# A change to a kernel

A Trainium2 kernel in Tile. Each change is traced through the code before it is run; then its result is given, and at the end why.

## The inputs

From the reference program:

~~~python
D_MODEL = 1024
BATCH = 1
SEQ = 256
DEPTH = 4
CHUNK = 64
N_MIXERS = 3
N_RET = (DEPTH + 2) // 3
N_CONV = (DEPTH + 1) // 3
N_SB = DEPTH // 3
RET_HEADS = 4
RET_DK = D_MODEL // RET_HEADS
RET_DV = 2 * D_MODEL // RET_HEADS
ROPE_BASE = 10000.0
CONV_WIDTH = 31
SB_HEADS = 16
SB_DH = D_MODEL // SB_HEADS
SB_BLOCK = 128
D_FF = 4 * D_MODEL
EPS = 1e-6
kernel_name = "hybrid_ret_conv_stickbreak_trunk"
_drawn_inputs = setup_inputs
def setup_inputs(seed: int = 0) -> dict:
    key = jax.random.key(seed)
    ks = iter(jax.random.split(key, 32))
    f32 = jnp.float32
    def nrm(shape, scale):
        return jax.random.normal(next(ks), shape, f32) * scale
    def gain(shape):
        return 1.0 + 0.02 * jax.random.normal(next(ks), shape, f32)
    D = D_MODEL
    return {
        "x": jax.random.normal(next(ks), (BATCH, SEQ, D), f32),
        "norm_mix": gain((DEPTH, D)),
        "norm_ffn": gain((DEPTH, D)),
        "ret_w_in": nrm((N_RET, D, 6 * D), D ** -0.5),
        "ret_q_norm": gain((N_RET, RET_DK)),
        "ret_k_norm": gain((N_RET, RET_DK)),
        "ret_gn_w": gain((N_RET, 2 * D)),
        "ret_gn_b": nrm((N_RET, 2 * D), 0.01),
        "ret_w_out": nrm((N_RET, 2 * D, D), (2 * D) ** -0.5),
        "conv_pw1_w": nrm((N_CONV, D, 2 * D), D ** -0.5),
        "conv_pw1_b": nrm((N_CONV, 2 * D), 0.01),
        "conv_dw_w": nrm((N_CONV, CONV_WIDTH, D), CONV_WIDTH ** -0.5),
        "conv_dw_b": nrm((N_CONV, D), 0.01),
        "conv_ln_w": gain((N_CONV, D)),
        "conv_ln_b": nrm((N_CONV, D), 0.01),
        "conv_pw2_w": nrm((N_CONV, D, D), D ** -0.5),
        "conv_pw2_b": nrm((N_CONV, D), 0.01),
        "sb_w_in": nrm((N_SB, D, 3 * D), D ** -0.5),
        "sb_q_norm": gain((N_SB, SB_DH)),
        "sb_k_norm": gain((N_SB, SB_DH)),
        "sb_w_out": nrm((N_SB, D, D), D ** -0.5),
        "ffn_w1": nrm((DEPTH, D, D_FF), D ** -0.5),
        "ffn_w2": nrm((DEPTH, D_FF, D), D_FF ** -0.5),
        "final_norm": gain((D,)),
    }
def setup_inputs(seed=0):
    import zlib
    import numpy as np
    out = dict(_drawn_inputs(seed))
    spreads = {}
    factors = {'ret_q_norm': 3.941,
     'ret_k_norm': 3.81,
     'ret_gn_w': 3.886,
     'ret_gn_b': 7.832,
     'conv_pw1_b': 8.0,
     'conv_dw_b': 5.859,
     'conv_ln_w': 5.426,
     'conv_ln_b': 8.0,
     'conv_pw2_b': 7.444,
     'sb_q_norm': 28.374,
     'sb_k_norm': 27.884,
     'final_norm': 8.431}
    for name, (base, spread) in spreads.items():
        noise = np.random.default_rng([zlib.crc32(name.encode()), seed]).standard_normal(out[name].shape)
        drawn = base * np.exp(spread * noise) if base else spread * noise
        out[name] = __import__('jax').numpy.asarray(drawn.astype(out[name].dtype))
    for name, factor in factors.items():
        out[name] = (out[name] * factor).astype(out[name].dtype)
    return out
~~~

## The kernel

This version passes the check below. Parts that the changes do not touch are left out, as marked.

~~~python
import numpy as np
from contextlib import ExitStack
import concourse.bass as bass
import concourse.tile as tile
from concourse import mybir
from concourse._compat import with_exitstack
F32 = mybir.dt.float32
F32R = mybir.dt.float32r
I32 = mybir.dt.int32
AF = mybir.ActivationFunctionType
ALU = mybir.AluOpType
AX = mybir.AxisListType
P = 128
D = 1024
S = 256
DFF = 4096
DEPTH = 4
NM = 3
RH = 4
DK = 256
DV = 512
CH = 64
CW = 31
SH = 16
DH = 64
EPS = 1e-6
DST = 6
SB_ORDER = (
    "p00 p01 r p02 p03 p10 n0 p11 p12 p13 t0 p20 n1 l0 s0 p21 w02 p22 p23 n2 w00 t1 p30 l1 p31 p32 s1"
    " w01 w12 p33 w10 t2 w11 v00 n3 l2 s2 v01 w22 v02 v03 t3 w20 v10 l3 v11 s3 w32 w21 v12 v13 w31 w30"
    " m0 m1",
    "m2 m3",
)
PET = (2, 3, 4, 5, 6, 7)
DVT = (0, 1)
NG = 8
HW = S + NG - 1
HL = S + CW
RAWW = 8 * HW
MANUAL = {mybir.EngineType.DVE, mybir.EngineType.PE, mybir.EngineType.Pool, mybir.EngineType.Activation}
NEG = -1e30
def _b_pair(name, l, c0, nkb):
    return [(name, l, "b", kb, c0) for kb in range(nkb)]
def _plan():
    u = []
    for i in range(DEPTH):
        kind, j = i % NM, i // NM
        if kind == 0:
            for h in range(RH):
                if i == h == 0:
                    u += [("ret_w_in", j, "qk", kb, 0) for kb in range(4)]
                    continue
                u += _b_pair("ret_w_in", j, h * DK, 2)
# ... lines 54 to 83 left out
PLAN = _plan()
NUNIT = len(PLAN)
UPC = 2
NCHUNK = NUNIT // UPC
# ... lines 88 to 98 left out
        o.reshape(P, nk, nc_)[...] = blk.reshape(nk, P, nc_).transpose(1, 0, 2)
    return out
def _param_cols():
    off, cols = 0, {}
    def add(key, n):
        nonlocal off
        cols[key] = off
        off += n
    add("norm_mix", DEPTH * 8)
# ... lines 108 to 114 left out
    add("pw1b", 16)
    add("dww", len(DVT) * CW)
    add("dwp", len(PET) * NG * 4)
    add("dwb", 8)
    add("lnw", 8)
# ... lines 120 to 125 left out
PCOL, NPCOL = _param_cols()
NP0 = 2 * DEPTH * 8
def _pack_params(inp):
    out = np.zeros((P, NPCOL), np.float32)
    def put(key, vec):
        v = vec.reshape(-1, P).T
        out[:, PCOL[key] : PCOL[key] + v.shape[1]] = v
    put("norm_mix", inp["norm_mix"])
    put("norm_ffn", inp["norm_ffn"])
# ... lines 135 to 141 left out
    dw = inp["conv_dw_w"][0]
    for i, t in enumerate(DVT):
        out[:, PCOL["dww"] + i * CW : PCOL["dww"] + (i + 1) * CW] = dw[:, t * P : (t + 1) * P].T
    for i, t in enumerate(PET):
        for g in range(NG):
            for s in range(4):
                if g + s:
                    v = dw[g + NG * s - 1, t * P : (t + 1) * P].reshape(4, 32).T
                    o = PCOL["dwp"] + (i * NG + g) * 4
                    out[32 * s : 32 * s + 32, o : o + 4] = v
    put("dwb", inp["conv_dw_b"][0])
# ... lines 153 to 160 left out
def _const_cols():
    off, cols = 0, {}
    for key, n in [
        ("id", P), ("neg", P), ("U", P), ("m1", P), ("sc", 4), ("o32", 32), ("id32", 32), ("sel", 4),
        ("cos", S), ("sin", S), ("D", RH * 384),
    ]:
        cols[key] = off
        off += n
    return cols, off
CCOL, NCCOL = _const_cols()
def _consts():
    out = np.zeros((P, NCCOL), np.float32)
    def put(key, a):
        out[:, CCOL[key] : CCOL[key] + a.shape[1]] = a
    r = np.arange(P)
# ... lines 176 to 180 left out
    put("id32", np.tile(np.eye(32), (4, 1)))
    put("sel", (r[:, None] // 32 == np.arange(4)[None, :]) / 32)
    put("sc", np.tile(np.array([[1 / 1024, 1 / 512, 1 / 256, 1 / 128]]), (P, 1)))
# ... lines 184 to 189 left out
    key, tok = t[:, None], t[None, :]
    same = key // CH == tok // CH
# ... lines 192 to 196 left out
    return out
def v3(ap, a, b):
    return ap.rearrange("p (a b) -> p a b", a=a, b=b)
class Trunk:
    def __init__(self, ctx, tc, xT, w, prm, cst, out):
        self.tc, self.nc = tc, tc.nc
        self.w_d, self.out_d, self.x_d = w, out, xT
        pool = lambda name, bufs, **k: ctx.enter_context(tc.tile_pool(name=name, bufs=bufs, **k))
        self.cp = pool("cp", 1)
        self.raw = pool("raw", 3)
# ... lines 207 to 212 left out
        self.prp = pool("prp", 3)
# ... lines 214 to 220 left out
        self.prm0 = self.cp.tile([P, NP0], F32, name="prm0", tag="prm0")
        self.prm = self.cp.tile([P, NPCOL - NP0], F32, name="prm", tag="prm")
        self.cst = self.cp.tile([P, NCCOL], F32, name="cst", tag="cst")
        self.rawt = self.raw.tile([P, RAWW], F32, name="raw0", tag="raw")
        self.raw1 = self.raw.tile([P, RAWW], F32, name="raw1", tag="raw")
        self.ones = self.cp.tile([P, 512], mybir.dt.bfloat16, name="ones", tag="ones")
# ... lines 227 to 229 left out
        for p in range(4):
            t = self.cp.tile([P, 512], F32, name=f"x{p}", tag=f"x{p}")
# ... lines 232 to 242 left out
    def warm(self, n):
        ps = self.mis()
        for _ in range(n):
            self.tc.keep_in_program_order(
                self.nc.tensor.matmul(ps, self.ones[:, :P], self.ones, start=True, stop=True, skip_group_check=True)
            )
    def nm(self, s):
        self.n += 1
        return f"{s}_{self.n}"
    def c(self, key, n, o=0):
        return self.cst[:, CCOL[key] + o : CCOL[key] + o + n]
    def p(self, key, o=0, n=1):
        a = PCOL[key] + o
        return self.prm0[:, a : a + n] if a < NP0 else self.prm[:, a - NP0 : a - NP0 + n]
    def sc(self, k):
        return self.c("sc", 1, {1024: 0, 512: 1, 256: 2, 128: 3}[k])
    def acc(self):
        return self.acc_p.tile([P, 512], F32, name=self.nm("acc"), tag="acc")
    def mis(self):
        return self.mis_p.tile([P, 512], F32, name=self.nm("mis"), tag="mis")
    def bigt(self, dt=F32):
        return self.big.tile([P, 512], dt, name=self.nm("big"), tag="big")
    def tmp(self, n=512, dt=F32):
        return self.t2.tile([P, 512], dt, name=self.nm("t2"), tag="t2")[:, :n]
    def col(self, n, tag):
        return self.colp.tile([P, n], F32, name=self.nm(tag), tag=tag)
    def unit(self, key):
        nc = self.nc
        assert PLAN[self.un] == key, (PLAN[self.un], key)
        o = self.un % UPC
        if o == 0 and self.un:
            self.rawt = self.raw1
            if self.un > UPC:
                self.rawt = self.raw.tile([P, RAWW], F32, name=self.nm("raw"), tag="raw")
                n = 1024 if self.un < 4 * UPC else UPC * 1024
                for o in range(0, UPC * 1024, n):
                    nc.sync.dma_start(self.rawt[:, o : o + n], self.w_d[self.un // UPC][:, o : o + n])
            i = self.un // UPC - DST
            if 0 <= i < RH:
                n = CCOL["D"] + i * 384
                self.tc.keep_in_program_order(nc.sync.dma_start(self.cst[:, n : n + 384], self.cst_d[:, n : n + 384]))
        o = self.un % UPC
        src = self.rawt[:, o * 1024 : (o + 1) * 1024]
        hi = self.wp.tile([P, 1024], F32R, name=self.nm("wh"), tag="wh")
        lo = self.wp.tile([P, 1024], F32R, name=self.nm("wl"), tag="wl")
        n = 512 if self.un < 2 * UPC else 1024
        for i in range(0, 1024, n):
            s = slice(i, i + n)
            nc.scalar.copy(hi[:, s], src[:, s])
            nc.vector.tensor_sub(lo[:, s], src[:, s], hi[:, s])
        self.un += 1
        return hi, lo
    def unit_raw(self, key, tiles):
        assert PLAN[self.un] == key, (PLAN[self.un], key)
        o = self.un % UPC * 1024
        for t in tiles:
            self.nc.sync.dma_start(t, self.w_d[self.un // UPC][:, o : o + 512])
            o += 512
        self.un += 1
        return tiles
    def table(self, name):
        self.tc.keep_in_program_order(self.nc.scalar.preload_act_table_set(name))
    def split(self, src, eng="act"):
        nc = self.nc
        o = self.bigt(F32R)
        (nc.scalar.copy if eng == "act" else nc.vector.tensor_copy)(o[:, :S], src)
        nc.vector.tensor_sub(o[:, S:], src, o[:, :S])
        return o
# ... lines 311 to 325 left out
    def colsum(self, dst, src, sc, start=True, stop=True):
        return self.nc.tensor.matmul(dst, src, sc, start=start, stop=stop, skip_group_check=True)
    def bcast(self, cols, tag, bufs=2):
        nc = self.nc
        ps = self.mis()
        for t in range(2):
            nc.tensor.matmul(
                ps[:, t * P : (t + 1) * P], cols[:, t : t + 1].to_broadcast([P, P]), self.id, start=True, stop=True
            )
        b = self.bc.tile([P, S], F32, name=self.nm(tag), tag=tag, bufs=bufs)
        nc.scalar.copy(b, ps[:, :S])
        return b
    def bcast_1(self, c, tag):
        nc = self.nc
        ps = self.mis()
        nc.tensor.matmul(ps[:, :P], c.to_broadcast([P, P]), self.id, start=True, stop=True)
        b = self.bc.tile([P, P], F32, name=self.nm(tag), tag=tag, bufs=1)
        nc.scalar.copy(b, ps[:, :P])
        return b
    def b2(self, b):
        return b.unsqueeze(1).to_broadcast([P, 2, S])
    def norm_begin(self):
        self.z = [None] * 8
        self.sq = None
    def norm_pair(self, p, wkey, wo, sq=True):
        nc = self.nc
        x = self.x[p]
        if wkey is not None:
            for j in range(2):
                s = slice(j * S, (j + 1) * S)
                wc = self.p(wkey, wo + 2 * p + j)
                z = self.zp.tile([P, 512], F32R, name=self.nm("z"), tag=f"z{2 * p + j}")
# ... lines 358 to 364 left out
    def norm_sq(self, p):
        nc = self.nc
        q = self.tmp()
        nc.scalar.activation(out=q, in_=self.x[p], func=AF.Square)
        if self.sq is None:
            self.sq = q
        else:
            a = self.tmp()
            (nc.vector if p == 3 and self.quick else nc.gpsimd).tensor_add(a, self.sq, q)
            self.sq = a
    def norm_r(self, halves=True):
        nc = self.nc
        sq, n = self.sq, 2
# ... lines 378 to 380 left out
        ps = self.mis()
# ... lines 382 to 389 left out
    def zs(self, k):
        return self.z[k]
    def mm_b(self, ps, w, acts, k0, first, last, before=None):
        nc = self.nc
        wh, wl = v3(w[0], 4, 256), v3(w[1], 4, 256)
        for kk in range(4):
            if before is not None:
                before(kk)
            a = acts(k0 + kk)
            ah, al = a[:, :S], a[:, S:]
            for m in range(2):
                o = ps[:, m * S : (m + 1) * S]
                cs = slice(m * P, (m + 1) * P)
                st = first and kk == 0 and m == 0
                en = last and kk == 3
                kw = dict(skip_group_check=True)
                nc.tensor.matmul(o, wh[:, kk, cs], ah, start=st, stop=False, **kw)
                nc.tensor.matmul(o, wh[:, kk, cs], al, start=False, stop=False, **kw)
                nc.tensor.matmul(o, wl[:, kk, cs], ah, start=False, stop=en, **kw)
    def mm_n(self, ps, w, acts, k0, first, last, ms):
        nc = self.nc
        wh, wl = v3(w[0], 4, 256), v3(w[1], 4, 256)
        kw = dict(skip_group_check=True)
        for kk in range(4):
            a = acts(k0 + kk)
            for m in ms:
                o = ps[m][:, :S]
                cs = slice(m * P, (m + 1) * P)
                nc.tensor.matmul(o, wh[:, kk, cs], a[:, :S], start=first and kk == 0, stop=False, **kw)
                nc.tensor.matmul(o, wh[:, kk, cs], a[:, S:], start=False, stop=False, **kw)
                nc.tensor.matmul(o, wl[:, kk, cs], a[:, :S], start=False, stop=last and kk == 3, **kw)
    def mm_w(self, ps, w, acts, k0, first, last):
        nc = self.nc
        wh, wl = v3(w[0], 4, 256), v3(w[1], 4, 256)
        kw = dict(skip_group_check=True)
        for kk in range(4):
            a = acts(k0 + kk)
            for m in range(2):
                cs = slice(m * P, (m + 1) * P)
                nc.tensor.matmul(ps[m], wh[:, kk, cs], a, start=first and kk == 0, stop=False, **kw)
                nc.tensor.matmul(ps[m][:, :S], wl[:, kk, cs], a[:, :S], start=False, stop=last and kk == 3, **kw)
    def pair_b(self, name, l, c0, acts, nkb=2):
        ps = self.acc()
        for kb in range(nkb):
            w = self.unit((name, l, "b", kb, c0))
            self.mm_b(ps, w, acts, kb * 4, kb == 0, kb == nkb - 1)
        return ps
    def pair_w(self, name, l, c0, acts, nkb=2):
        nc = self.nc
        ps = [self.acc(), self.acc()]
        for kb in range(nkb):
            w = self.unit((name, l, "b", kb, c0))
            self.mm_w(ps, w, acts, kb * 4, kb == 0, kb == nkb - 1)
        return self.sum_w(ps)
    def sum_w(self, ps):
        nc = self.nc
        o = self.tmp()
        for m in range(2):
            s = slice(m * S, (m + 1) * S)
            nc.scalar.copy(o[:, s], ps[m][:, S:])
            nc.vector.tensor_add(o[:, s], ps[m][:, :S], o[:, s])
        return o
    def pairs_qk(self, name, l, c0):
        nc = self.nc
        ps = [[self.acc(), self.acc()], [self.mis(), self.mis()]]
        kw = dict(skip_group_check=True)
# ... lines 456 to 467 left out
    def res_pairs(self, name, l, acts, nkb, group, evac, before=None):
        for g in range(4 // group):
            ps = [self.acc() for _ in range(group)]
            for kb in range(nkb):
                if before is not None:
                    before(kb)
                for p in range(group):
                    w = self.unit((name, l, "b", kb, (g * group + p) * 256))
                    self.mm_b(ps[p], w, acts, kb * 4, kb == 0, kb == nkb - 1)
                    if kb == nkb - 1:
                        evac(g * group + p, ps[p])
# ... lines 479 to 539 left out
    def final_sum(self, q, m):
        for t in range(2):
            self.tc.keep_in_program_order(self.colsum(
                self.fst[:, t : t + 1], q[:, m * S + t * P : m * S + (t + 1) * P], self.sc(1024), False, m == 1
            ))
    def turn(self, p, xw, js=(0, 1), ts=(1, 0)):
        nc = self.nc
        for j in js:
            for t in ts:
                c = (p % 2) * S + j * P
                self.tc.keep_in_program_order(
                    nc.tensor.transpose(self.rows[t][:, c : c + P], xw[:, j * S + t * P : j * S + (t + 1) * P], self.id)
                )
# ... lines 553 to 555 left out
        ps = [self.acc(), self.acc()]
# ... lines 557 to 600 left out
    def retention(self, j, nxt):
# ... lines 602 to 669 left out
        for h in range(RH):
# ... lines 671 to 675 left out
            for t in range(2):
# ... lines 677 to 684 left out
                else:
# ... lines 686 to 689 left out
                    vt += [vh, vl]
            v.append(vt)
            ps = self.mis()
            for e in range(2):
                s = e * S
                nc.tensor.matmul(ps[:, :S], k[h][:, s : s + P], q[h][:, s : s + S], start=e == 0, stop=e == 1)
            for e in range(2):
# ... lines 697 to 699 left out
                )
            a = self.tmp(S), self.bigt()[:, :P]
            for t, (c0, c1) in enumerate(((0, S), (S, S + P))):
                nc.vector.scalar_tensor_tensor(
                    out=a[t], in0=ps[:, c0:c1], scalar=ck[:, t * 4 + h : t * 4 + h + 1],
                    in1=self.c("D", c1 - c0, h * 384 + c0), op0=ALU.mult, op1=ALU.mult,
                )
            A.append((self.split(a[0]), a[1]))
        y = []
        for h in range(RH):
            yb = [self.mis(), self.mis()]
            for d in range(4):
                o = yb[d // 2][:, (d % 2) * S : (d % 2 + 1) * S]
                ds = slice(d * P, (d + 1) * P)
                (vh, vl, v1), (a0, a1) = v[h], A[h]
                kw = dict(skip_group_check=True)
# ... lines 716 to 720 left out
            for e in range(2):
                s = self.tmp()
                nc.scalar.activation(out=s, in_=yb[e], func=AF.Square)
                sq.append(s)
            ss = self.tmp()
            nc.gpsimd.tensor_add(ss, sq[0], sq[1])
            sh = self.tmp(S)
            nc.gpsimd.tensor_add(sh, ss[:, :S], ss[:, S:])
            vr = self.mis()
            for t in range(2):
                self.colsum(vr[:, t : t + 1], sh[:, t * P : (t + 1) * P], self.sc(512))
            m = self.col(2, "vm2")
            fh = v3(fq, 2, 4)[:, :, h]
            nc.vector.tensor_mul(m, vr[:, :2], v3(fq2, 2, 4)[:, :, h])
            nc.vector.tensor_scalar(out=m, in0=m, scalar1=EPS, scalar2=None, op0=ALU.add)
            rs = self.rsqrt(m, 2, "v")
            G = self.col(2, "G")
            nc.vector.tensor_mul(G, rs, fh)
            sg = []
            for p in range(2):
                ps = self.pair_b("ret_w_in", j, 4 * D + h * DV + p * 256, self.zs)
                t = self.tmp()
                nc.vector.tensor_mul(v3(t, 2, S), v3(ps, 2, S), self.b2(rb))
                s = self.bigt()
                nc.scalar.activation(out=s, in_=t, func=AF.Silu)
                sg.append(s)
                if p == 0:
                    Gb = self.bcast(G, "Gb")
            for e in range(2):
                u = self.tmp()
                nc.vector.tensor_mul(v3(u, 2, S), v3(yb[e], 2, S), self.b2(Gb))
                a = self.tmp()
                for f in range(2):
                    cc = h * 4 + e * 2 + f
                    s = slice(f * S, (f + 1) * S)
                    nc.scalar.activation(
                        out=a[:, s], in_=u[:, s], func=AF.Identity,
                        scale=self.p(("gw", j), cc), bias=self.p(("gb", j), cc),
                    )
                pr = self.tmp()
                nc.vector.tensor_mul(pr, a, sg[e])
                y += [self.split(pr[:, :S], "dve"), self.split(pr[:, S:], "dve")]
        self.out_proj("ret_w_out", j, y, 4, 2, nxt)
    def out_begin(self, nxt, bias=None):
        nc = self.nc
        self.norm_begin()
        def evac(p, ps):
            x = self.x[p]
            if bias is None:
                nc.vector.tensor_add(x, ps, x)
            else:
                for f in range(2):
                    s = slice(f * S, (f + 1) * S)
                    nc.vector.scalar_tensor_tensor(
                        out=x[:, s], in0=ps[:, s], scalar=self.p(bias, 2 * p + f), in1=x[:, s],
                        op0=ALU.add, op1=ALU.add,
                    )
            self.norm_pair(p, *nxt)
        return evac
    def out_proj(self, name, l, y, nkb, group, nxt, bias=None, before=None):
        self.res_pairs(name, l, lambda k: y[k], nkb, group, self.out_begin(nxt, bias), before)
    def mm_a(self, ps, w, kb):
        nc = self.nc
        wh, wl = v3(w[0], 2, 512), v3(w[1], 2, 512)
        for kk in range(2):
            k = kb * 2 + kk
            z = self.zs(k)
            zh, zl = z[:, :S], z[:, S:]
            for t in range(2):
                s = slice(t * P, (t + 1) * P)
                nc.tensor.matmul(ps[t], zh[:, s], wh[:, kk], start=k == 0, stop=False, skip_group_check=True)
                nc.tensor.matmul(ps[t], zh[:, s], wl[:, kk], start=False, stop=False, skip_group_check=True)
                nc.tensor.matmul(ps[t], zl[:, s], wh[:, kk], start=False, stop=k == 7, skip_group_check=True)
    def conv(self, j, nxt):
        nc = self.nc
        self.table("sigmoid_and_others")
        hc = []
        rb = None
        strip, h4 = {}, {}
        for i, d in enumerate(PET):
            strip[d] = []
            for b in range(NG // 4):
                o = self.bigt()
                nc.gpsimd.tensor_mul(
                    v3(o, 16, 32), self.c("id32", 32).unsqueeze(1).to_broadcast([P, 16, 32]),
                    self.p("dwp", (i * NG + b * 4) * 4, 16).unsqueeze(2).to_broadcast([P, 16, 32]),
                )
                strip[d].append(o)
        def spread(d):
            rows = self.dram.tile([2, 4, 32, HL], F32, name=self.nm("hd"), tag="hd")
            for i in range(2):
                nc.sync.dma_start(rows[i].rearrange("j c u -> (j c) u"), hc[d + i][:, :HL])
            t = self.raw.tile([P, RAWW], F32, name=self.nm("raw"), tag="raw")
            for s in range(4):
                nc.sync.dma_start(
                    v3(t[32 * s : 32 * s + 32], 8, HW),
                    rows.rearrange("i j c u -> c (i j) u")[:, :, NG * s : NG * s + HW],
                )
            for i in range(2):
                h4[d + i] = t[:, i * 4 * HW : (i + 1) * 4 * HW]
        def gate_in(p, pg):
            u, sg = self.tmp(), self.tmp()
            nc.vector.tensor_mul(v3(u, 2, S), v3(pg, 2, S), self.b2(rb))
            for f in range(2):
                s = slice(f * S, (f + 1) * S)
                nc.scalar.activation(out=sg[:, s], in_=u[:, s], func=AF.Sigmoid, bias=self.p("pw1b", 8 + 2 * p + f))
            return sg
        def glu(p, pa, sg):
            va = self.tmp()
            nc.vector.tensor_mul(v3(va, 2, S), v3(pa, 2, S), self.b2(rb))
            for f in range(2):
                s = slice(f * S, (f + 1) * S)
                o = self.bigt()
                nc.gpsimd.memset(o[:, :CW], 0.0)
                nc.vector.scalar_tensor_tensor(
                    out=o[:, CW : CW + S], in0=va[:, s], scalar=self.p("pw1b", 2 * p + f), in1=sg[:, s],
                    op0=ALU.add, op1=ALU.mult,
                )
                hc.append(o)
        with self.tc.manual_schedule(engines={mybir.EngineType.PE, mybir.EngineType.DVE}):
            w = [self.unit(("conv_pw1_w", j, "b", kb, c)) for c in (D, 0) for kb in range(2)]
            pg, pa = self.acc(), self.acc()
            self.mm_b(pg, w[0], self.zs, 0, True, False)
            self.mm_b(pg, w[1], self.zs, 4, False, True, lambda kk: self.norm_r(False) if kk == 3 else None)
            self.mm_b(pa, w[2], self.zs, 0, True, False)
            rb = self.bcast(self.r, "rb")
            sg = gate_in(0, pg)
            self.mm_b(pa, w[3], self.zs, 4, False, True)
            glu(0, pa, sg)
        for p in range(1, 4):
            pg = self.pair_b("conv_pw1_w", j, D + p * 256, self.zs)
            pa = self.pair_b("conv_pw1_w", j, p * 256, self.zs)
            if p == 3:
                spread(2)
                spread(4)
            glu(p, pa, gate_in(p, pg))
        spread(6)
        self.table("silu_and_others")
        tap = lambda t, w: hc[t][:, w + 1 : w + 1 + S]
        wc = lambda t, w: self.p("dww", DVT.index(t) * CW + w)
        db = lambda t: self.p("dwb", t)
        kw = dict(skip_group_check=True)
        cc = [self.bigt() for _ in range(8)]
        halves = lambda t: (t()[:, :S], t()[:, :S])
        r0, r1 = halves(self.mis), halves(self.bigt)
        pb, pbs = {}, [self.acc() for _ in range(4)]
        for i, d in enumerate(PET):
            pb[d] = pbs[i % 4][:, (i // 4) * S : (i // 4 + 1) * S]
        def tap_dve(t, w, a, first=False, bias=False):
            if bias:
                nc.vector.tensor_scalar(
                    out=a, in0=tap(t, w), scalar1=wc(t, w), scalar2=db(t), op0=ALU.mult, op1=ALU.add
                )
            elif first:
                nc.vector.tensor_scalar(out=a, in0=tap(t, w), scalar1=wc(t, w), scalar2=None, op0=ALU.mult)
            else:
                nc.vector.scalar_tensor_tensor(out=a, in0=tap(t, w), scalar=wc(t, w), in1=a, op0=ALU.mult, op1=ALU.add)
        def tap_pool(t, w, a, first=False, bias=False):
            pr = a if first else self.prp.tile([P, S], F32, name=self.nm("pr"), tag="pr")
            if bias:
                nc.scalar.activation(out=pr, in_=tap(t, w), func=AF.Identity, scale=wc(t, w), bias=db(t))
            else:
                nc.scalar.activation(out=pr, in_=tap(t, w), func=AF.Copy, scale=wc(t, w))
            if not first:
                nc.gpsimd.tensor_add(a, a, pr)
        def hs(h, o=0):
            return slice(o + h * P, o + (h + 1) * P)
        def taps_pe(d, h, gs=range(NG)):
            for g, j in ((g, j) for g in gs for j in range(4)):
                nc.tensor.matmul(
                    pb[d][32 * j : 32 * j + 32, hs(h)],
                    strip[d][g // 4][:, ((g % 4) * 4 + j) * 32 : ((g % 4) * 4 + j + 1) * 32],
                    h4[d][:, hs(h, j * HW + g)], start=g == 0, stop=g == NG - 1, **kw,
                )
        L = {}
        def square(d, *h):
            s = hs(h[0]) if h else slice(0, S)
            nc.scalar.activation(out=cc[d][:, S:][:, s], in_=cc[d][:, s], func=AF.Square)
        def stats(h, *ds):
            if ("st", h) not in L:
                L["st", h] = self.mis()
            for d in ds:
                o = 32 * (d % 4)
                nc.tensor.matmul(
                    L["st", h][o : o + 32, :S], self.c("o32", 32), v3(cc[d], 2, S)[:, :, hs(h)],
                    start=d < 4, stop=d + 4 > (7 if h == 0 else 6), **kw,
                )
        def stats_out(h):
            L["sm", h] = self.tmp(S)
            nc.scalar.copy(L["sm", h], L["st", h][:, :S])
            L["sc", h] = self.mis()
        def cols(h, src, sc, first=False, last=False):
            for e in range(2):
                self.colsum(L["sc", h][:, e : e + 1], src[e], self.sc(sc), first and e == 0, last)
        def cols_st(h, last):
            cols(h, [L["sm", h][:, hs(e)] for e in range(2)], 128, first=True, last=last)
        def cols_tile(h, d, last):
            cols(h, [cc[d][:, hs(h, e * S)] for e in range(2)], 1024, last=last)
        def mean_in(h):
            L["mc", h] = self.col(1, "lnc")
            nc.vector.tensor_copy(L["mc", h], L["sc", h][:, :1])
        def mean_out(h):
            L["mb", h] = self.bcast_1(L["mc", h], f"lnb{h}")
        def scale_in(h):
            mc, m2, m = L["mc", h], self.col(1, "lnm2"), self.col(1, "lnm")
            nc.vector.tensor_mul(m2, mc, mc)
            nc.vector.scalar_tensor_tensor(
                out=m, in0=L["sc", h][:, 1:2], scalar=EPS, in1=m2, op0=ALU.add, op1=ALU.subtract
            )
            L["rs", h] = self.rsqrt(m, 1, "v")
        def scale_out(h):
            L["rb", h] = self.bcast_1(L["rs", h], f"lnr{h}")
        def sum_1():
            nc.gpsimd.tensor_add(cc[1][:, :S], r1[0], r1[1])
        def shift_a():
            L["ps"] = self.mis()
            for t in range(2):
                self.colsum(L["ps"][:, t : t + 1], cc[1][:, t * P : (t + 1) * P], self.sc(128))
        def shift_b():
            s0 = self.col(2, "lns")
            nc.vector.tensor_copy(s0, L["ps"][:, :2])
            L["s"] = self.bcast(s0, "Gb")
        def shift_c():
            nc.gpsimd.tensor_sub(cc[1][:, :S], cc[1][:, :S], L["s"])
        def fin(d, a, b):
            c = cc[d][:, :S]
            nc.vector.tensor_sub(c, a, L["s"])
            nc.vector.tensor_add(c, c, b)
        def fin_pe(h, *ds):
            for d in ds:
                nc.vector.scalar_tensor_tensor(
                    out=cc[d][:, hs(h)], in0=pb[d][:, hs(h)], scalar=db(d), in1=L["s"][:, hs(h)],
                    op0=ALU.add, op1=ALU.subtract,
                )
                square(d, h)
        y = {}
        def swish_mean(h, *ds):
            for d in ds:
                c = cc[d][:, hs(h)]
                nc.vector.tensor_sub(c, c, L["mb", h])
        def swish(h, *ds):
            def begin(d):
                c = cc[d][:, hs(h)]
                nc.vector.tensor_mul(c, c, L["rb", h])
                ak = dict(in_=c, func=AF.Silu, scale=self.p("lnw", d), bias=self.p("lnb", d))
                if d >= 4:
                    if d not in y:
                        y[d] = self.bigt(F32R)
                    nc.scalar.activation(out=y[d][:, hs(h)], **ak)
                nc.scalar.activation(out=c, **ak)
            def end(d):
                if d >= 4:
                    nc.vector.tensor_sub(y[d][:, hs(h, S)], cc[d][:, hs(h)], y[d][:, hs(h)])
            begin(ds[0])
            for d, e in zip(ds, ds[1:] + (None,)):
                if e is not None:
                    begin(e)
                end(d)
        def mm_h(p, kks, h):
            for kk in kks:
                w = v3(W[p][kk // 2], 2, 256)
                for m in range(2):
                    nc.tensor.matmul(
                        ps[p][:, m * S : (m + 1) * S][:, hs(h)], w[:, kk % 2, m * P : (m + 1) * P], cc[kk][:, hs(h)],
                        start=kk == m == h == 0, stop=False, **kw,
                    )
        key = lambda kb, p: ("conv_pw2_w", j, "b", kb, p * 256)
        with self.tc.manual_schedule(engines=MANUAL):
            for w in range(CW):
                tap_pool(1, w, r1[w % 2], w < 2, w == 0)
                tap_dve(0, w, r0[w % 2], w < 2, w == 0)
            sum_1()
            W = [self.unit_raw(key(0, p), [(self.tmp if p < 2 else self.bigt)() for _ in range(2)]) for p in range(4)]
            taps_pe(2, 0)
            shift_a()
            taps_pe(3, 0)
            shift_b()
            shift_c()
            square(1)
            taps_pe(4, 0)
            fin_pe(0, 2, 3, 4)
            fin(0, *r0)
            square(0)
            taps_pe(5, 0)
            fin_pe(0, 5)
            taps_pe(6, 0)
            fin_pe(0, 6)
            stats(0, 0, 1, 2, 3)
            taps_pe(7, 0)
            fin_pe(0, 7)
            taps_pe(2, 1)
            stats(0, 4, 5, 6, 7)
            stats_out(0)
            taps_pe(3, 1, range(4))
            cols_st(0, True)
            mean_in(0)
            taps_pe(3, 1, range(4, NG))
            mean_out(0)
            scale_in(0)
            swish_mean(0, 0, 1, 2, 3)
            taps_pe(4, 1)
            scale_out(0)
            fin_pe(1, 2, 3)
            taps_pe(5, 1)
            swish(0, 0, 1, 2, 3)
            fin_pe(1, 4)
            stats(1, 0, 1, 2, 3)
            taps_pe(6, 1)
            fin_pe(1, 5)
            swish_mean(0, 4, 5, 6, 7)
            fin_pe(1, 6)
            taps_pe(7, 1, range(4))
            stats(1, 4, 5, 6)
            stats_out(1)
            taps_pe(7, 1, range(4, NG))
            fin_pe(1, 7)
            ps = [self.acc() for _ in range(4)]
            mm_h(0, range(2), 0)
            cols_st(1, False)
            mm_h(0, range(2, 3), 0)
            cols_tile(1, 7, True)
            mean_in(1)
            mm_h(0, range(3, 4), 0)
            mm_h(1, range(2), 0)
            mean_out(1)
            scale_in(1)
            swish_mean(1, 0, 1, 2, 3)
            mm_h(1, range(2, 4), 0)
            mm_h(2, range(3), 0)
            scale_out(1)
            mm_h(2, range(3, 4), 0)
            mm_h(3, range(4), 0)
            swish(1, 0, 1, 2, 3)
            for p in range(4):
                mm_h(p, range(4), 1)
            swish_mean(1, 4, 5, 6, 7)
            swish(0, 4, 5, 6, 7)
            swish(1, 4, 5, 6, 7)
        evac = self.out_begin(nxt, "pw2b")
        for p in range(4):
            self.mm_b(ps[p], self.unit(key(1, p)), lambda k: y[k], 4, False, True)
            evac(p, ps[p])
    def stick(self, j, nxt):
        nc = self.nc
        self.table("natural_log_exp_and_others")
        kw = dict(skip_group_check=True)
        Ur, m1r, idr, negr = (self.cp.tile([P, P], F32R, name=f"{k}r", tag=f"{k}r") for k in ("U", "m1", "id", "neg"))
        for t, key in ((Ur, "U"), (m1r, "m1"), (idr, "id"), (negr, "neg")):
            nc.vector.tensor_copy(t, self.c(key, P))
        G = {}
        def proj(b, kb):
            if kb == 0:
                G["p", b] = self.acc(), self.acc()
            w = self.unit(("sb_w_in", j, "qk", kb, b * 256))
            self.mm_a(G["p", b], w, kb)
        def rnorm():
            self.norm_r(False)
            G["r64"], G["rr"] = self.col(2, "r64"), self.col(4, "rr")
            nc.vector.tensor_scalar(out=G["r64"], in0=self.r2, scalar1=1.0 / DH, scalar2=None, op0=ALU.mult)
            rr = v3(G["rr"], 2, 2)
            nc.vector.tensor_scalar(out=rr[:, :, 0], in0=self.r, scalar1=DH ** -0.5, scalar2=None, op0=ALU.mult)
            nc.vector.tensor_copy(rr[:, :, 1], self.r)
        def norm(b):
            pss = G["p", b]
            m = self.col(16, "qkm")
            for t in range(2):
                sq = self.tmp()
                nc.scalar.activation(out=sq, in_=pss[t], func=AF.Square)
                ss = self.col(8, f"sbs{t}")
                nc.vector.tensor_reduce(out=ss, in_=v3(sq, 8, DH), op=ALU.add, axis=AX.X)
                nc.vector.tensor_scalar(
                    out=m[:, t * 8 : t * 8 + 8], in0=ss, scalar1=G["r64"][:, t : t + 1], scalar2=EPS,
                    op0=ALU.mult, op1=ALU.add,
                )
            rs = self.rsqrt(m, 16, "qk")
            f = self.col(16, "sbf")
            nc.vector.tensor_mul(v3(f, 4, 4), v3(rs, 4, 4), G["rr"].unsqueeze(2).to_broadcast([P, 4, 4]))
            for t in range(2):
                sc = self.tmp()
                nc.vector.tensor_mul(
                    v3(sc, 8, DH), v3(pss[t], 8, DH), f[:, t * 8 : t * 8 + 8].unsqueeze(2).to_broadcast([P, 8, DH])
                )
                G["sc", b, t] = sc
        def trans(b):
            for isk in range(2):
                pt = self.mis()
                for pr in range(2):
                    for t in range(2):
                        nc.tensor.transpose(
                            pt[:, pr * S + t * P : pr * S + (t + 1) * P],
                            G["sc", b, t][:, isk * S + pr * P : isk * S + (pr + 1) * P], self.id,
                        )
                if isk:
                    G["k", b] = self.bigt()
                    nc.scalar.activation(out=G["k", b], in_=pt, func=AF.Copy, scale=self.p("sk"))
                else:
                    G["q", b] = self.bigt(), self.bigt()
                    for e, g in enumerate(("sqe", "sqo")):
                        nc.scalar.activation(out=G["q", b][e], in_=pt, func=AF.Copy, scale=self.p(g))
        def logits(b):
            z2, z0, z1 = self.mis(), self.mis(), self.mis()
            zb = G["z", b] = [z0, z1, z2]
            kT, qT = G["k", b], G["q", b]
            for h in range(4):
                pr, e = divmod(h, 2)
                nc.tensor.matmul(
                    zb[2][:, h * P : (h + 1) * P], kT[:, pr * S + P : (pr + 1) * S],
                    qT[e][:, pr * S + P : (pr + 1) * S], start=h == 0, stop=False, **kw,
                )
            nc.tensor.matmul(v3(zb[2], 4, P), idr, negr.unsqueeze(1).to_broadcast([P, 4, P]), start=False, stop=True, **kw)
            for pr in range(2):
                for e in range(2):
                    nc.tensor.matmul(
                        zb[pr][:, e * S : (e + 1) * S], kT[:, pr * S : pr * S + P],
                        qT[e][:, pr * S : (pr + 1) * S], start=e == 0, stop=False, **kw,
                    )
                nc.tensor.matmul(
                    v3(zb[pr], 2, S)[:, :, :P], idr, negr.unsqueeze(1).to_broadcast([P, 2, P]),
                    start=False, stop=True, **kw,
                )
        def soft(b):
            zb = G["z", b]
            for i in (2, 0, 1):
                ab, ex, ln, l = self.tmp(), self.tmp(), self.tmp(), self.tmp()
                nc.scalar.activation(out=ab, in_=zb[i], func=AF.Abs)
                nc.scalar.activation(out=ex, in_=ab, func=AF.Exp, scale=-1.0)
                nc.scalar.activation(out=ln, in_=ex, func=AF.Ln, bias=1.0)
                nc.vector.scalar_tensor_tensor(out=l, in0=zb[i], scalar=0.0, in1=ln, op0=ALU.max, op1=ALU.add)
                lh, ll = self.bigt(F32R), self.bigt(F32R)
                nc.vector.tensor_copy(lh, l)
                nc.vector.tensor_sub(ll, l, lh)
                G["l", b, i] = lh, ll
        def weights(b, i):
            zb = G["z", b]
            for x in G["l", b, i]:
                nc.tensor.matmul(zb[i], Ur, x, start=False, stop=True, **kw)
            if i < 2:
                o = v3(zb[i], 2, S)[:, :, P:]
                for x in G["l", b, 2]:
                    nc.tensor.matmul(o, m1r, v3(x[:, i * S : (i + 1) * S], 2, P), start=False, stop=True, **kw)
            G["A", b, i] = self.bigt()
            nc.scalar.activation(out=G["A", b, i], in_=zb[i], func=AF.Exp)
        def values(cb, kb):
            if kb == 0:
                G["pv", cb] = self.acc(), self.acc()
            pv = G["pv", cb]
            w = self.unit(("sb_w_in", j, "a", kb, 2 * D + cb * 512))
            self.mm_a(pv, w, kb)
            if kb == 3:
                for t in range(2):
                    G["v", cb, t] = self.bigt()
                    nc.scalar.activation(out=G["v", cb, t], in_=pv[t], func=AF.Copy, scale=self.r[:, t : t + 1])
        def mix(b):
            A = [G["A", b, i] for i in range(3)]
            yb = self.mis()
            for h in range(4):
                pr, e = divmod(h, 2)
                hd = b * 4 + h
                vs = slice((hd % 8) * DH, (hd % 8 + 1) * DH)
                o = yb[e * DH : (e + 1) * DH, pr * S : (pr + 1) * S]
                nc.tensor.matmul(
                    o, G["v", hd // 8, 0][:, vs], A[pr][:, e * S : (e + 1) * S], start=True, stop=False, **kw
# ... lines 1183 to 1191 left out
        def go(steps):
            for step in steps.split():
                table[step[0]](*(int(c) for c in step[1:]))
        def between(kb):
            if kb == 1:
                go(SB_ORDER[1])
# ... lines 1198 to 1200 left out
    def run(self):
        self.epsc = self.cp.tile([P, 1], F32, name="epsc", tag="epsc")
# ... lines 1203 to 1214 left out
@with_exitstack
def trunk_kernel(ctx: ExitStack, tc: tile.TileContext, *args):
    Trunk(ctx, tc, *args).run()
def kernel(**inputs):
# ... lines 1219 to 1229 left out
    args = [
        nc.dram_tensor(n, a.shape, mybir.dt.from_np(a.dtype), kind="ExternalInput").ap() for n, a in arrays.items()
    ]
    args.append(nc.dram_tensor("out_0", (S, D), F32, kind="ExternalOutput").ap())
# ... lines 1234 to 1239 left out
~~~

## The check

Each version is built for the chip and then run in the instruction-level simulator with its race detector on. The run must end, and the outputs must be finite and agree with the reference within bounds. A version can fail by a data race, a semaphore race, a deadlock, NaN or inf, wrong values, a read of memory that it has not written, or a refusal by the build. The simulator fills memory that was never written with NaN and refuses most reads of bytes that still belong to an earlier tile. Tile gives a tile its slot at its first write; tiles of one tag take their slots in the order in which the code first writes them, while other ready work may be reordered; a deadlock over slots is found when the kernel is built.

## Change 1, to the kernel above

~~~diff
--- before.py
+++ after.py
@@ -31,8 +31,8 @@
     " m0 m1",
     "m2 m3",
 )
-PET = (2, 3, 4, 5, 6, 7)
-DVT = (0, 1)
+PET = (2, 3, 4, 5, 6)
+DVT = (0, 1, 7)
 NG = 8
 HW = S + NG - 1
 HL = S + CW
@@ -806,17 +806,17 @@
                     self.p("dwp", (i * NG + b * 4) * 4, 16).unsqueeze(2).to_broadcast([P, 16, 32]),
                 )
                 strip[d].append(o)
-        def spread(d):
+        def spread(d, n=2):
             rows = self.dram.tile([2, 4, 32, HL], F32, name=self.nm("hd"), tag="hd")
-            for i in range(2):
+            for i in range(n):
                 nc.sync.dma_start(rows[i].rearrange("j c u -> (j c) u"), hc[d + i][:, :HL])
             t = self.raw.tile([P, RAWW], F32, name=self.nm("raw"), tag="raw")
             for s in range(4):
                 nc.sync.dma_start(
-                    v3(t[32 * s : 32 * s + 32], 8, HW),
-                    rows.rearrange("i j c u -> c (i j) u")[:, :, NG * s : NG * s + HW],
-                )
-            for i in range(2):
+                    v3(t[32 * s : 32 * s + 32, : n * 4 * HW], n * 4, HW),
+                    rows[:n].rearrange("i j c u -> c (i j) u")[:, :, NG * s : NG * s + HW],
+                )
+            for i in range(n):
                 h4[d + i] = t[:, i * 4 * HW : (i + 1) * 4 * HW]
         def gate_in(p, pg):
             u, sg = self.tmp(), self.tmp()
@@ -854,37 +854,38 @@
                 spread(2)
                 spread(4)
             glu(p, pa, gate_in(p, pg))
-        spread(6)
+        spread(6, 1)
         self.table("silu_and_others")
-        tap = lambda t, w: hc[t][:, w + 1 : w + 1 + S]
+        def hs(h, o=0):
+            return slice(o + h * P, o + (h + 1) * P)
+        tap = lambda t, w, h=None: hc[t][:, w + 1 : w + 1 + S] if h is None else hc[t][:, hs(h, w + 1)]
         wc = lambda t, w: self.p("dww", DVT.index(t) * CW + w)
         db = lambda t: self.p("dwb", t)
         kw = dict(skip_group_check=True)
         cc = [self.bigt() for _ in range(8)]
-        halves = lambda t: (t()[:, :S], t()[:, :S])
-        r0, r1 = halves(self.mis), halves(self.bigt)
+        halves = lambda t, n: (t[:, :n], t[:, S : S + n])
+        r0, r1 = halves(self.mis(), S), halves(self.bigt(), S)
+        r7 = halves(self.mis(), P), halves(self.bigt(), P)
         pb, pbs = {}, [self.acc() for _ in range(4)]
         for i, d in enumerate(PET):
             pb[d] = pbs[i % 4][:, (i // 4) * S : (i // 4 + 1) * S]
-        def tap_dve(t, w, a, first=False, bias=False):
+        def tap_dve(t, w, a, first=False, bias=False, h=None):
             if bias:
                 nc.vector.tensor_scalar(
-                    out=a, in0=tap(t, w), scalar1=wc(t, w), scalar2=db(t), op0=ALU.mult, op1=ALU.add
+                    out=a, in0=tap(t, w, h), scalar1=wc(t, w), scalar2=db(t), op0=ALU.mult, op1=ALU.add
                 )
             elif first:
-                nc.vector.tensor_scalar(out=a, in0=tap(t, w), scalar1=wc(t, w), scalar2=None, op0=ALU.mult)
+                nc.vector.tensor_scalar(out=a, in0=tap(t, w, h), scalar1=wc(t, w), scalar2=None, op0=ALU.mult)
             else:
-                nc.vector.scalar_tensor_tensor(out=a, in0=tap(t, w), scalar=wc(t, w), in1=a, op0=ALU.mult, op1=ALU.add)
-        def tap_pool(t, w, a, first=False, bias=False):
-            pr = a if first else self.prp.tile([P, S], F32, name=self.nm("pr"), tag="pr")
+                nc.vector.scalar_tensor_tensor(out=a, in0=tap(t, w, h), scalar=wc(t, w), in1=a, op0=ALU.mult, op1=ALU.add)
+        def tap_pool(t, w, a, first=False, bias=False, h=None):
+            pr = a if first else self.prp.tile([P, S], F32, name=self.nm("pr"), tag="pr")[:, : a.shape[1]]
             if bias:
-                nc.scalar.activation(out=pr, in_=tap(t, w), func=AF.Identity, scale=wc(t, w), bias=db(t))
+                nc.scalar.activation(out=pr, in_=tap(t, w, h), func=AF.Identity, scale=wc(t, w), bias=db(t))
             else:
-                nc.scalar.activation(out=pr, in_=tap(t, w), func=AF.Copy, scale=wc(t, w))
+                nc.scalar.activation(out=pr, in_=tap(t, w, h), func=AF.Copy, scale=wc(t, w))
             if not first:
                 nc.gpsimd.tensor_add(a, a, pr)
-        def hs(h, o=0):
-            return slice(o + h * P, o + (h + 1) * P)
         def taps_pe(d, h, gs=range(NG)):
             for g, j in ((g, j) for g in gs for j in range(4)):
                 nc.tensor.matmul(
@@ -903,7 +904,7 @@
                 o = 32 * (d % 4)
                 nc.tensor.matmul(
                     L["st", h][o : o + 32, :S], self.c("o32", 32), v3(cc[d], 2, S)[:, :, hs(h)],
-                    start=d < 4, stop=d + 4 > (7 if h == 0 else 6), **kw,
+                    start=d < 4, stop=d >= 4 or h == 1 and d == 2, **kw,
                 )
         def stats_out(h):
             L["sm", h] = self.tmp(S)
@@ -937,15 +938,29 @@
             for t in range(2):
                 self.colsum(L["ps"][:, t : t + 1], cc[1][:, t * P : (t + 1) * P], self.sc(128))
         def shift_b():
-            s0 = self.col(2, "lns")
-            nc.vector.tensor_copy(s0, L["ps"][:, :2])
-            L["s"] = self.bcast(s0, "Gb")
+            L["s0"] = self.col(2, "lns")
+            nc.vector.tensor_copy(L["s0"], L["ps"][:, :2])
+        def shift_bb():
+            L["s"] = self.bcast(L["s0"], "Gb")
         def shift_c():
             nc.gpsimd.tensor_sub(cc[1][:, :S], cc[1][:, :S], L["s"])
         def fin(d, a, b):
             c = cc[d][:, :S]
             nc.vector.tensor_sub(c, a, L["s"])
             nc.vector.tensor_add(c, c, b)
+        def taps_7(ws):
+            for w in ws:
+                tap_pool(7, w, r7[1][w % 2], w < 2, w == 0, 1)
+                tap_dve(7, w, r7[0][w % 2], w < 2, w == 0, 0)
+        def fin_7(h):
+            c, s = cc[7][:, hs(h)], L["s"][:, hs(h)]
+            if h:
+                nc.gpsimd.tensor_add(c, *r7[1])
+                nc.gpsimd.tensor_sub(c, c, s)
+            else:
+                nc.vector.tensor_sub(c, r7[0][0], s)
+                nc.vector.tensor_add(c, c, r7[0][1])
+            square(7, h)
         def fin_pe(h, *ds):
             for d in ds:
                 nc.vector.scalar_tensor_tensor(
@@ -993,72 +1008,82 @@
             W = [self.unit_raw(key(0, p), [(self.tmp if p < 2 else self.bigt)() for _ in range(2)]) for p in range(4)]
             taps_pe(2, 0)
             shift_a()
+            taps_7(range(4))
+            shift_b()
             taps_pe(3, 0)
-            shift_b()
+            shift_bb()
+            taps_7(range(4, 12))
+            taps_pe(4, 0)
             shift_c()
-            square(1)
-            taps_pe(4, 0)
             fin_pe(0, 2, 3, 4)
             fin(0, *r0)
             square(0)
+            square(1)
+            taps_7(range(12, 20))
             taps_pe(5, 0)
             fin_pe(0, 5)
+            taps_7(range(20, 28))
             taps_pe(6, 0)
+            stats(0, 0, 1, 2, 3)
             fin_pe(0, 6)
-            stats(0, 0, 1, 2, 3)
-            taps_pe(7, 0)
-            fin_pe(0, 7)
+            taps_7(range(28, CW))
+            fin_7(0)
             taps_pe(2, 1)
+            taps_pe(3, 1, range(4))
             stats(0, 4, 5, 6, 7)
             stats_out(0)
-            taps_pe(3, 1, range(4))
+            fin_pe(1, 2)
+            taps_pe(3, 1, range(4, NG))
             cols_st(0, True)
             mean_in(0)
-            taps_pe(3, 1, range(4, NG))
+            taps_pe(4, 1, range(4))
             mean_out(0)
             scale_in(0)
             swish_mean(0, 0, 1, 2, 3)
-            taps_pe(4, 1)
+            fin_pe(1, 3)
+            fin_7(1)
+            taps_pe(4, 1, range(4, NG))
+            taps_pe(5, 1, range(4))
             scale_out(0)
-            fin_pe(1, 2, 3)
-            taps_pe(5, 1)
+            fin_pe(1, 4)
+            taps_pe(5, 1, range(4, NG))
             swish(0, 0, 1, 2, 3)
-            fin_pe(1, 4)
+            fin_pe(1, 5)
             stats(1, 0, 1, 2, 3)
-            taps_pe(6, 1)
-            fin_pe(1, 5)
+            taps_pe(6, 1, range(4))
+            stats(1, 4, 5, 7)
+            stats_out(1)
             swish_mean(0, 4, 5, 6, 7)
+            swish(0, 4, 5)
+            taps_pe(6, 1, range(4, NG))
             fin_pe(1, 6)
-            taps_pe(7, 1, range(4))
-            stats(1, 4, 5, 6)
-            stats_out(1)
-            taps_pe(7, 1, range(4, NG))
-            fin_pe(1, 7)
             ps = [self.acc() for _ in range(4)]
             mm_h(0, range(2), 0)
             cols_st(1, False)
             mm_h(0, range(2, 3), 0)
-            cols_tile(1, 7, True)
+            cols_tile(1, 6, True)
             mean_in(1)
             mm_h(0, range(3, 4), 0)
             mm_h(1, range(2), 0)
             mean_out(1)
             scale_in(1)
+            W1 = [self.unit(key(1, 0))]
             swish_mean(1, 0, 1, 2, 3)
+            swish(0, 6, 7)
             mm_h(1, range(2, 4), 0)
             mm_h(2, range(3), 0)
             scale_out(1)
             mm_h(2, range(3, 4), 0)
             mm_h(3, range(4), 0)
             swish(1, 0, 1, 2, 3)
+            W1.append(self.unit(key(1, 1)))
             for p in range(4):
                 mm_h(p, range(4), 1)
             swish_mean(1, 4, 5, 6, 7)
-            swish(0, 4, 5, 6, 7)
             swish(1, 4, 5, 6, 7)
         evac = self.out_begin(nxt, "pw2b")
         for p in range(4):
-            self.mm_b(ps[p], self.unit(key(1, p)), lambda k: y[k], 4, False, True)
+            self.mm_b(ps[p], W1.pop(0) if W1 else self.unit(key(1, p)), lambda k: y[k], 4, False, True)
             evac(p, ps[p])
     def stick(self, j, nxt):
         nc = self.nc
~~~

### Trace

1. Hunks in order.
 - `PET` drops 7 and `DVT` gains it: resizes `dwp`, `dww`, `strip`, `pb`.
 - `spread(d, n=2)`: DRAM tile `hd`, raw tile `raw`; `spread(6, 1)` moves one tile.
 - `hs` moves up, and `tap` gets a half argument.
 - `halves` takes a tile; `r7` adds one `mis` bank and one `big` tile.
 - `tap_dve` and `tap_pool` take `h`; `pr` is sliced to the width of `a`.
 - `stats` gets a new `stop`; `shift_b` is split into `shift_b` and `shift_bb`.
 - `taps_7` and `fin_7` are new.
 - The manual sequence is reordered; `cols_tile(1, 6)` replaces `cols_tile(1, 7)`; `W1` pulls two `unit` calls into the block.

2. Parameters. `dww` is 3*31 = 93 columns and `dwp` is 5*8*4 = 160, so the total falls by one column. Packing writes tile 7 at i = 2, and `wc(7, w)` reads `DVT.index(7) * CW + w` = 62 + w. For d = 6, i = 4: the strip reads `(4*8 + b*4)*4`, i.e. 128..143 and 144..159, the last inside 160. Packing uses the same i. The indices agree.

3. `spread(6, 1)`. Does anything read an unwritten part? `rows[0]` gets hc[6][:, :287]. For s = 3 the read covers 24..286, inside HL = 287. The destination is `t[96:128, :1052]` viewed as 4 x 263, and `rows[:1]` merges (i j) to 4. `taps_pe(6, ·)` reads at most column 3*263 + 7 + 255 = 1051. `rows[1]` is neither written nor read. With n = 2 the expressions reduce to the old ones.

4. Taps of tile 7. `tap(7, w, h)` is hc[7][:, w+1+128h : w+1+128h+128]; at w = 30, h = 1 it ends at column 287, and glu wrote 0..286. The ranges 0-3, 4-11, 12-19, 20-27, 28-30 cover each tap once. w = 0 writes the bias form into r7[·][0], w = 1 writes r7[·][1] by plain multiplication, and w = 2 accumulates into [0] (`w < 2` is false). Nothing is read before it is written. Half 0 goes to DVE in the PSUM tile, half 1 to ACT and Pool in SBUF. Pool adds `r7[1]` and `pr`, both SBUF. The Trainium skill forbids GpSimd any PSUM operand; `fin_7(1)` uses `r7[1]`, `cc[7]` and `L["s"]`, all SBUF. `fin_7(0)` takes one PSUM input per DVE instruction, within the limit of one, and the writes are fp32.

5. PSUM slots of tag `mis`: can r7 exhaust them? The pool size is not printed. In `SB_ORDER`, "w02 ... w00 t1 p30 l1" has the z tile of w01 live while l1 takes three more, so the passing code needs at least 4. First writes in code order: r0; `shift_a`'s ps; r7 (three live); `shift_b` ends ps; `shift_bb`'s broadcast takes the third again and ends at its copy. `fin(0, *r0)` ends r0 before `stats(0, ...)` first writes st0. `fin_7(0)` ends r7 before `cols_st(0)`. Later st is read out before sc is first written, and sc and one broadcast make two. The count stays below four.

6. `big` slots. In the old code the first write of cc[7] comes with 12 strips, 4 W tiles and 8 cc live: 24. In the new code, at cc[6]: 10 strips + 4 W + 7 cc + r7[1] + hc[7] = 23; at cc[7] hc[7] has had its last read, so 10 + 4 + 8 + 1 = 23. `y[4]`, `y[5]` are first written after strips 2..5 and the first tile of strip 6 are released and r7[1] is consumed: 1 + 4 + 8 + 2 = 15; y[6] and y[7] come with strip 6 gone too. The older peak is not exceeded.

7. PSUM `pb`. d = 2 and d = 6 share pbs[0]; 3, 4 and 5 have a bank each. `start=g == 0` clears bits over bank x quadrant, so could an interrupted group lose its bits? The interrupted groups are (3,1), (4,1), (5,1), (6,1). Between their two pieces the PE writes only `mis` banks. Group (4,1) ends before (5,1) begins, and (2,1) is complete before (6,1). `fin_pe(0, 6)` precedes `taps_pe(2, 1)` in code, so the same-bank dependency points forward.

8. `stats`. h = 0: d 0..3 start their quadrants, 4..7 follow with stop; square(0), square(1), fin_pe(0, 2, 3) stand before the first call, and fin_pe(0, 4), (0, 5), (0, 6), fin_7(0) before the second. h = 1: 0..3, then 4, 5, 7, with quadrants 0, 1, 3 stopped by the latter and quadrant 2 by `h == 1 and d == 2`. Tile 6 enters through `cols_tile(1, 6, True)` after `fin_pe(1, 6)`. Every tile is counted once. All four quadrants are written before `stats_out(1)` copies 128 partitions.

9. The shift. `shift_a` reads cc[1] before `shift_c`; `L["s0"]` is written in `shift_b` before `shift_bb`; `L["s"]` exists before `shift_c`, `fin_pe`, `fin` and `fin_7`. square(1) moved but stays after shift_c. Good.

10. Earlier swish. `swish(0, 4, 5)` and `swish(0, 6, 7)` need `L["rb", 0]`, from `scale_out(0)` before, and `swish_mean(0, 4..7)`, before. They touch only columns hs(0) of cc, while the pending `stats(1, ...)` and `cols_tile(1, 6)` read hs(1) columns. Each of y's hi and lo halves is written for both h before `mm_b`.

11. `W1`. `PLAN[self.un] == key`: after four `unit_raw` calls the next keys are (1,0), (1,1), then p = 2, 3; pops come in that order. Could the raw DMA block? Tag `raw` has 3 slots, all taken by the three spreads; the slot of `spread(2)` is freed by `taps_pe(3, 1)`, earlier in code than the `unit` call. The p = 2 chunk takes a slot freed after taps (5,1). `wh`/`wl` need two live pairs, and the first manual block already holds four units at once. No backward wait arises.

12. `acc`: `ps` is taken after `fin_pe(1, 6)`, the last reader of pbs, so all four banks are free in code order. fin_pe(1, 2..6) each follow the complete taps of their tile.

13. Names: `key` and `hs` are defined before use; `r7`, `L["s0"]` and `W1` likewise. `a.shape[1]` is 256 for r1 and 128 for r7.

14. Weighing. The riskiest new access is the extra `mis` bank of r7 in a pool of probably four; it closes by `fin(0, *r0)` preceding the first `stats` call and `fin_7(0)` preceding `cols_st(0)`. The second is the raw slot for `W1`, closed by `taps_pe(3, 1, range(4, NG))`. The hidden pool sizes leave a small residue. No fault was found on the printed lines, so the forecast is a pass.

Verdict before the run: it passes the check (chance of passing: 86 in 100).

### Result

The version passed the check.

## Why change 1 passed

A near version deadlocked:

~~~text
DeadlockException: Deadlock detected!
Tile mis_856_4884 (needed by I-5068, InstTensorScalarPtr from kernel.py::878) is waiting for a slot of tag 'mis' of pool 'mis' (bufs=4); all of that tag's slots are held by mis_851_4879, mis_852_4880, mis_855_4883, mis_900_5062.
Tile raw_961_5626 (needed by I-5627, InstDMACopy from kernel.py::279) is waiting for a slot of tag 'raw' of pool 'raw' (bufs=3); all of that tag's slots are held by raw_833_4837, raw_835_4845, raw_842_4865.
If the tiles on a line above must be live at the same time, raise bufs= for their tag or give some of them another tag.
  line 1259, in kernel: with tile.TileContext(nc, schedule_with_timeline_sim=True) as tc:
~~~

From that version to this one:

~~~diff
--- before.py
+++ after.py
@@ -864,7 +864,7 @@
         kw = dict(skip_group_check=True)
         cc = [self.bigt() for _ in range(8)]
-        halves = lambda t: (t()[:, :S], t()[:, :S])
-        r0, r1 = halves(self.mis), halves(self.bigt)
-        r7 = [tuple(r[:, :P] for r in halves(t)) for t in (self.mis, self.bigt)]
+        halves = lambda t, n: (t[:, :n], t[:, S : S + n])
+        r0, r1 = halves(self.mis(), S), halves(self.bigt(), S)
+        r7 = halves(self.mis(), P), halves(self.bigt(), P)
         pb, pbs = {}, [self.acc() for _ in range(4)]
         for i, d in enumerate(PET):
~~~

It could most easily have broken in the four-slot `mis` tag. `halves = lambda t, n: (t[:, :n], t[:, S : S + n])` cuts both accumulators out of one tile, so r0 holds one slot and `r7[0]` holds one. With `shift_a`'s `L["ps"]` that makes three, and `shift_bb`'s broadcast takes a slot only after `shift_b` has read the last of `L["ps"]`.

In the near version each call of `t()` made its own tile. r0 held two slots (likely mis_851_4879 and mis_852_4880), `L["ps"]` one (likely mis_900_5062) and `r7[0][0]` one (likely mis_855_4883).

Tap w = 1 of `taps_7(range(4))` first writes `r7[0][1]` with a `tensor_scalar`; it is the waiting mis_856_4884. The `L["ps"]` slot is freed by `shift_b`, which stands later in the same manually ordered DVE stream; r0 is freed by `fin(0, *r0)`, later still.

The raw_961_5626 line is likely a consequence: PE halts at `shift_bb`, so the `taps_pe(3, 1, ...)` that would free a raw slot never run.

The deciding rule, that a tile takes its slot at its first write and that this write waits while all slots of the tag are held, comes from the check's text and the message. Neither of them states that a slot comes free after its tile's last reader.

On a chip. No chip run of this version is shown, and a pass in the simulator leaves that open.

The trace in hindsight. The forecast was right. Step 5 decided it: it counted r0, `L["ps"]` and r7 as three live `mis` tiles and followed each to its last reader. It did not name the `halves` line that makes r0 one tile.

Step 14's "the extra `mis` bank of r7", like step 1's "`r7` adds one `mis` bank and one `big` tile", is true of r7 alone but not of the total: the kernel before the change gave r0 two `mis` tiles, this one gives r0 one and r7 one, so the total stays two, and r1 and r7 share out two `big` tiles in the same way. Step 14's closing lines also leave out the `halves` line.

The message settles one doubt: `mis` has bufs=4, which steps 5 and 14 inferred. It also repeats that `raw` has bufs=3, which step 11 read from the printed pool line. The pass shows only that the unprinted size of `big` suffices; step 6 compared peaks.

To carry over. When a change adds a long-lived accumulator to a small tag under a manual schedule, count how many tiles each helper call creates, and check that every slot the next first write needs is freed earlier in the written order.
